# A change to a kernel

A Trainium2 kernel in raw Bass. Each change is traced through the code before it is run; then its result is given, and at the end why.

## The inputs

From the reference program:

~~~python
D_MODEL = 2048
BATCH = 1
SEQ = 256
DEPTH = 2
GRID_W = 64
CTX_LEN = 256
Q_BLOCK = 128
ROPE_THETA = 10000.0
EPS = 1e-6
ALPHA = (2 * DEPTH) ** 0.25
BETA = (8 * DEPTH) ** -0.25
N_EVEN = (DEPTH + 1) // 2
N_ODD = DEPTH // 2
CONV_WIDTH = D_MODEL // 2
CONV_SIZE = 3
MLA_HEADS = D_MODEL // 256
MLA_Q_RANK = 512
MLA_KV_RANK = 512
MLA_NOPE = 128
MLA_ROPE = 64
MLA_V = 128
MIX_EVEN = CONV_WIDTH + MLA_HEADS * MLA_V
EVEN_IN = 3 * CONV_WIDTH + MLA_Q_RANK + MLA_KV_RANK + MLA_ROPE + MIX_EVEN
GQA_HEAD_DIM = 128
GQA_HEADS = D_MODEL // GQA_HEAD_DIM
GQA_KV_HEADS = GQA_HEADS // 4
GQA_GROUP = GQA_HEADS // GQA_KV_HEADS
MIX_ODD = GQA_HEADS * GQA_HEAD_DIM
ODD_IN = MIX_ODD + 2 * GQA_KV_HEADS * GQA_HEAD_DIM + MIX_ODD
D_MIX = D_MODEL
GLA_W = D_MIX // 4
GDN_W = D_MIX // 4
DIFF_W = D_MIX // 2
GLA_HEADS = 4
GLA_DV = GLA_W // GLA_HEADS
GLA_DK = GLA_DV // 2
GLA_RANK = 16
GLA_TAU = 16.0
GDN_HEADS = 4
GDN_D = GDN_W // GDN_HEADS
CONV_K = 4
DIFF_HEADS = 4
CHUNK = 64
def setup_inputs(seed=0):
    out = dict(first_inputs(seed))
    for name, value in second_inputs(seed + 1).items():
        if name != "x":
            out[name + "_2"] = value
    return out
def setup_inputs(seed=0):
    import zlib
    import numpy as np
    out = dict(_drawn_inputs(seed))
    spreads = {}
    factors = {'ctx': 8.0,
     'c_ctx': 3.923,
     'b_mod': 8.0,
     'a_q_norm': 8.0,
     'a_w_qb': 8.0,
     'a_kv_norm': 8.0,
     'a_w_kvb': 3.843,
     'c_q_norm': 8.0,
     'c_k_norm': 8.0,
     'norm_w_2': 3.267,
     'b_ada_2': 3.562,
     'gla_b_lr_2': 8.0,
     'gla_norm_w_2': 8.0,
     'gdn_norm_w_2': 6.489,
     'diff_q_norm_w_2': 8.0,
     'diff_k_norm_w_2': 8.0,
     'diff_norm_w_2': 7.708}
    for name, (base, spread) in spreads.items():
        noise = np.random.default_rng([zlib.crc32(name.encode()), seed]).standard_normal(out[name].shape)
        drawn = base * np.exp(spread * noise) if base else spread * noise
        out[name] = __import__('jax').numpy.asarray(drawn.astype(out[name].dtype))
    for name, factor in factors.items():
        out[name] = (out[name] * factor).astype(out[name].dtype)
    return out
~~~

## The kernel

This version passes the check below. Parts that the changes do not touch are left out, as marked.

~~~python
from contextlib import ExitStack, contextmanager
import numpy as np
import concourse.bass as bass
from concourse import mybir
ALU = mybir.AluOpType
ACT = mybir.ActivationFunctionType
F32 = mybir.dt.float32
F32R = mybir.dt.float32r
I32 = mybir.dt.int32
U32 = mybir.dt.uint32
AX = mybir.AxisListType
P = 128
D = 2048
KT = D // P
SEQ = 256
CTX = 256
T = SEQ + CTX
DEPTH = 2
GRID_W = 64
EPS = 1e-6
ALPHA = (2 * DEPTH) ** 0.25
CONV_W = D // 2
CT = CONV_W // P
RANK = 512
RT = RANK // P
MLA_H = 8
ROPE_D = 64
MLA_DQ = P + ROPE_D
GQA_H = 16
GQA_KV = 4
GLA_H = 4
GLA_DK = 64
GLA_TAU = 16.0
GLR = 16
GDN_H = 4
DIFF_H = 4
CHUNK = 64
NCH = SEQ // CHUNK
LAM_INIT = [0.8 - 0.6 * float(np.exp(-0.3 * l)) for l in range(DEPTH)]
BW = 256
LEAD = 2
RAW, HALF = 4, 3
SHIFT_SCALE = 16
A_TILES = 49
X_PIECES, X_PIECE = 8, 1024
PHASES = [("ac_in", A_TILES), ("ax_in", A_TILES), ("ac_out", 16), ("ax_out", 16), ("cc_in", 8), ("cx_in", 40),
          ("c_out", 16), ("s_in2", 60), ("s_out2", 16), ("s_in3", 60), ("s_out3", 16)]
FIRST = {}
_b = 0
for _name, _n in PHASES:
    FIRST[_name] = (_b, _n)
    _b += _n
TILES = _b
class Tile:
    def __init__(self, q):
        self.q = q
        self.slot, self.up, self.bank = q % RAW, q % HALF, q % 2
        self.fill = 16 * (q // RAW + 1)
        self.split = self.done = q + 1
        self.uses = q // 2 + 1
        self.reuse = q - RAW + 1
def tile_of(phase, j):
    return Tile(FIRST[phase][0] + j)
VALUE_TILES = {"cc_in": range(4, 8), "cx_in": range(4, 8), "s_in2": [4, 5, 6, 7] + list(range(44, 52)),
               "s_in3": [4, 5, 6, 7] + list(range(44, 52))}
VALUE_NO = {}
for _name, _js in VALUE_TILES.items():
    for _j in _js:
        VALUE_NO[FIRST[_name][0] + _j] = len(VALUE_NO)
MOD_BLOCKS = [(0, j) for j in range(16, 24)] + [(1, j) for j in range(16)] + [(1, j) for j in range(16, 24)] + \
             [(2, j) for j in range(24)] + [(3, j) for j in range(24)]
GEMV_BLOCKS = 24
GEMV_UNITS = 8 * GEMV_BLOCKS
POOL_BLOCKS = MOD_BLOCKS[GEMV_BLOCKS:]
POOL_UNITS = 4 * len(POOL_BLOCKS)
# ... lines 76 to 86 stand in the diff
        tiles += [q] * (by(q) - len(tiles))
    assert len(tiles) == total
    return tiles
GEMV_TILE, POOL_TILE = unit_tiles(gemv_units_by, GEMV_UNITS), unit_tiles(pool_units_by, POOL_UNITS)
GEMV_AT, GEMV_COLS_AT, MOD_COLS_AT = {}, {}, {}
for _m in range(GEMV_UNITS):
    GEMV_AT.setdefault(max(GEMV_TILE[_m] - 2, 1), []).append(_m)
for _n in range(GEMV_BLOCKS):
    GEMV_COLS_AT[max(GEMV_TILE[8 * _n + 7] - 2, 1) + 1] = _n
for _p in range(len(POOL_BLOCKS)):
    _q = POOL_TILE[4 * _p + 3] - 1
    while _q in MOD_COLS_AT or _q in VALUE_NO or _q + 1 in GEMV_COLS_AT:
        _q += 1
    MOD_COLS_AT[_q] = _p
def own_bank(q):
    return any(FIRST[n][0] <= q < FIRST[n][0] + FIRST[n][1]
               for n in ("ac_out", "ax_out", "cc_in", "c_out", "s_out2", "s_out3"))
def columns_before(phase):
    return sum(q + 1 < FIRST[phase][0] for q in MOD_COLS_AT)
ROWS = {}
for _tile, _items in enumerate([
    [("b_mod", 96)],
    [("b_ada_2", 96), ("ln_g", 32)],
    [("ln_b", 32), ("norm_w_2", 32), ("a_q_norm", 4), ("a_kv_norm", 4), ("a_conv_w", 24),
     ("diff_lambda_2", 8), ("c_q_norm", 1), ("c_k_norm", 1), ("gla_norm_w_2", 2), ("gdn_norm_w_2", 2)],
    [("gdn_conv_w_2", 96), ("diff_q_norm_w_2", 2), ("diff_k_norm_w_2", 2), ("diff_norm_w_2", 4),
     ("gla_b_lr_2", 4)],
]):
    _at = _tile * P
    for _name, _n in _items:
        ROWS[_name] = (_at, _n)
        _at += _n
ROW_TILES = 4
def shape_constants():
    eye = np.eye(P, dtype=np.float32)
    def rotation(dim, group):
        r = np.zeros((P, P), np.float32)
        for g in range(0, dim, group):
            for i in range(group // 2):
                r[g + i, g + group // 2 + i] = -1.0
                r[g + group // 2 + i, g + i] = 1.0
        return r.T
    def tables(dim):
        rows, cols = np.arange(SEQ) // GRID_W, np.arange(SEQ) % GRID_W
        half = dim // 4
        inv = np.float32(10000.0) ** (-np.arange(half, dtype=np.float32) / np.float32(half))
        ang = np.zeros((P, SEQ), np.float32)
        for g, pos in enumerate((rows, cols)):
            a = pos.astype(np.float32)[None, :] * inv[:, None]
            ang[g * 2 * half:g * 2 * half + half] = a
            ang[g * 2 * half + half:(g + 1) * 2 * half] = a
        return np.cos(ang).astype(np.float32), np.sin(ang).astype(np.float32)
    s, c = np.arange(P)[:, None], np.arange(P)[None, :]
    same = (s // CHUNK) == (c // CHUNK)
    parts = {
        "ident": eye,
        "rot64": rotation(P, ROPE_D // 2),
        "rot128g": rotation(P, P // 2),
        "rot128": rotation(P, P),
        "incl": (same & (s <= c)).astype(np.float32),
        "causal": np.where(c <= s, 0.0, -1e30).astype(np.float32),
    }
    for lev in range(6):
        m = 1 << lev
        parts[f"level{lev}"] = ((s // (2 * m) == c // (2 * m)) & (s % (2 * m) < m) & (c % (2 * m) >= m)).astype(np.float32)
    parts["pick"] = np.zeros((P, 16), np.float32)
    parts["pick"][:, 7] = 1.0
    parts["keep"] = np.tile((np.arange(SEQ) % CHUNK != 0).astype(np.float32), (P, 1))
    parts["cos64"], parts["sin64"] = tables(ROPE_D)
    for table in (parts["cos64"], parts["sin64"]):
        table[ROPE_D:, 0:P] = table[0:ROPE_D, P:SEQ]
    parts["cos128"], parts["sin128"] = tables(P)
    parts["group_sum"] = (np.arange(P)[:, None] % 32 == np.arange(3)[None, :]).astype(np.float32)
    half = P // 2
    inv = np.float32(10000.0) ** (-np.arange(half, dtype=np.float32) / np.float32(half))
    parts["inv_freq"] = np.concatenate([inv, inv])[:, None].astype(np.float32)
# ... lines 163 to 180 left out
class Both:
    def __init__(self, *paces):
        self.paces = paces
    def upto(self, slot):
        for pace in self.paces:
            pace.upto(slot)
class Pace:
    def __init__(self, gen):
        self.gen = gen
        self.due = next(gen, None)
    def upto(self, slot):
        while self.due is not None and self.due <= slot:
            self.due = next(self.gen, None)
# ... lines 194 to 308 left out
def build(nc, io, out):
    with ExitStack() as ctx:
# ... lines 311 to 316 left out
        with ExitStack() as first:
            X, H, M, S, ring, E = [first.enter_context(nc.sbuf_tensor(name, shape, F32)) for name, shape in big]
# ... lines 319 to 536 left out
        X_STEPS = {"a_in": 0, "ac_out": 16, "ax_out": 20, "cc_in": 24, "cx_in": 28, "c_out": 32, "s_in2": 36,
                   "s_out2": 40, "s_in3": 44, "s_out3": 48}
# ... lines 539 to 669 left out
        def _(act):
# ... lines 671 to 780 left out
            for s, phase in enumerate(("ac_in", "ax_in")):
# ... lines 782 to 807 left out
                chain = Pace(mla(s))
                for j in range(A_TILES):
# ... lines 810 to 817 left out
                    chain.upto(2 * j)
                    if q0 + j + 1 in GEMV_COLS_AT:
                        gemv_rows_out(GEMV_COLS_AT[q0 + j + 1])
                    chain.upto(2 * j + 1)
                read_a(A_TILES - 1)
                chain.upto(1000)
# ... lines 824 to 850 left out
            for phase, chain in (("ac_out", Pace(turn_y())), ("ax_out", Pace(norm(0, XH, H_hi)))):
                for j in range(16):
# ... lines 853 to 857 left out
                    chain.upto(2 * j + 1)
                chain.upto(1000)
            def read_kv(phase, j):
                tl = tile_of(phase, j)
                first = SEQ if phase == "cc_in" else 0
                if j < 4:
                    result(tl, K1[:, j, first:first + SEQ])
# ... lines 865 to 870 left out
            chain = Pace(norm(1, X256, M2))
            for j in range(8):
# ... lines 873 to 875 left out
                chain.upto(2 * j)
                values_kv("cc_in", j - 1)
                chain.upto(2 * j + 1)
            read_kv("cc_in", 7)
            chain.upto(1000)
            def gqa():
                AS = AG
                def after_v(name):
                    act.wait_ge(VG.sem, VG.at(name))
                def after_p(name):
                    act.wait_ge(PG.sem, PG.at(name))
                yield 9
                results_read(act, "cx_in", 2, 3)
                AS.done(act.activation(sq_k1, K1, ACT.Square), "ksq")
                yield 10
                after_v("kms")
                AS.done(act.activation(krow, krow, ACT.Sqrt), "kroot")
                def q_squares(g):
                    if g >= 2:
                        after_p(f"qsum{g - 2}")
                    results_read(act, "cx_in", 10 + 4 * g, 11 + 4 * g)
                    AS.done(act.activation(sq_q1[g % 2], M2[:, 4 * g:4 * g + 4, :], ACT.Square), f"qsq{g}")
                for n in range(34):
                    if n < 32 and n % 8 == 0:
                        g = n // 8
                        if g == 0:
                            yield unit_slot(n) - 3
                            after_v("kd")
                            q_squares(0)
                        yield unit_slot(n) - 2
                        after_v(f"qms{g}")
                        sc = small[:, 32 + 8 * (g % 2):40 + 8 * (g % 2)]
                        AS.done(act.activation(sc, sc, ACT.Sqrt), f"qroot{g}")
                        yield unit_slot(n) - 1
                    yield unit_slot(n)
                    if n < 32:
                        after_v(f"nm{n}")
                        sc = 32 + 8 * (n // 8 % 2) + 4 * (n % 2) + n // 2 % 4
                        AS.done(act.activation(Pm1[n % 2], G[2 + n % 2][:, :], ACT.Exp, bias=small[:, 8 + n % 8:9 + n % 8],
                                               scale=small[:, sc:sc + 1], accum_out=small[:, 16 + n % 8:17 + n % 8]), f"e{n}")
                    if 1 <= n < 33:
                        after_p(f"t{n - 1}")
                        AS.done(act.activation(PT1[(n - 1) % 2], A[0][:, :], ACT.Copy), f"c{n - 1}")
                    if n >= 2 and n % 2:
                        hd = (n - 2) // 2
                        after_p(f"v{n - 2}")
                        AS.done(act.activation(XH[:, hd, :], A[1 + hd % 2][:, 0:SEQ], ACT.Copy), f"o{hd}")
                    if n in SQUARES_AT:
                        q_squares(SQUARES_AT[n])
            def read_c(j):
                tl = tile_of("cx_in", j)
                if j < 8:
                    read_kv("cx_in", j)
                elif j < 24:
                    result(tl, M2[:, j - 8, :])
                else:
                    act.wait_ge(gate1_used, j - 24 + 1)
                    result(tl, gt1[j % 2], P, ACT.Silu)
            def round_y(i):
                round_part(X_STEPS["c_out"] + i, quarter(HR2, i), quarter(XH, i))
            chain = Pace(gqa())
            for j in range(40):
                if j:
                    read_c(j - 1)
                upper(FIRST["cx_in"][0] + j + LEAD)
                chain.upto(2 * j)
                if j == 0:
                    values_kv("cc_in", 7)
                values_kv("cx_in", j - 1)
                if j in (30, 34, 38):
                    round_y((j - 30) // 4)
                chain.upto(2 * j + 1)
            read_c(39)
            chain.upto(1000)
            round_y(3)
            act.wait_ge(AG.sem, AG.at("e31"))
            for i in range(DEPTH):
                act.dma_start(lr_w[:, i * SEQ:(i + 1) * SEQ], io["gla_w_lr_2"][i]).then_inc(extras_in, 16)
            act.dma_start(S[:, 0:SEQ].bitcast(I32), io["positions_2"].partition_broadcast(P).rearrange("q a t -> q (a t)"))\
               .then_inc(extras_in, 16)
            for j in range(16):
# ... lines 957 to 963 stand in the diff
            A2 = AN[2]
            for i in range(4):
                act.wait_ge(VN[2].sem, VN[2].at(f"cen{i}"))
                A2.done(act.activation(quarter(H_hi, i), quarter(X256, i), ACT.Square), f"sq{i}")
            act.wait_ge(PN[2].sem, PN[2].at("var_part"))
            A2.done(act.activation(rstd, A[1][:, 0:SEQ], ACT.Copy), "var_kept")
            act.wait_ge(VN[2].sem, VN[2].at("ve"))
            A2.done(act.activation(rstd, rstd, ACT.Sqrt), "rt")
            for i in range(4):
                act.wait_ge(VN[2].sem, VN[2].at(f"xn{i}"))
                for k in (4 * i + 2, 4 * i + 3):
                    ins = act.activation(X256[:, k, :], X256[:, k, :], ACT.Identity, bias=prm("ln_b", KT + k),
                                         scale=prm("ln_g", KT + k))
                    if k % 4 == 2:
                        a.mark(ins)
                A2.done(ins, f"xa{i}")
                act.wait_ge(A2.sem, A2.did)
                act.wait_ge(VN[2].sem, VN[2].at(f"xd{i}"))
                if i == 0:
                    act.wait_ge(PN[2].sem, PN[2].at("var"))
                A2.done(act.activation(quarter(H_hi, i), quarter(X256, i), ACT.Square), f"xs{i}")
            act.wait_ge(PN[2].sem, PN[2].at("ms_part"))
            A2.done(act.activation(rstd, A[2][:, 0:SEQ], ACT.Copy), "ms_kept")
            def after_v(name, l):
                act.wait_ge(dve_step, VS.at(name, l))
            def after_p(name, l):
                act.wait_ge(pe_step, PS.at(name, l))
            def take_root(name, ap):
                act.wait_ge(root_in, root(name))
                act.activation(ap, ap, ACT.Sqrt).then_inc(root_out, 1)
            for l in (2, 3):
                ph = f"s_in{l}"
                at = MOD_AT[l]
                take_root(f"norm{l}", S[:, 0:SEQ])
                for i in range(4):
                    act.wait_ge(h_norm, 4 * (l - 2) + i + 1)
                    for k in range(4 * i + 1, 4 * i + 4):
                        a.mark(act.activation(SLO[:, k, :], SLO[:, k, :], ACT.Identity, bias=mod[:, at + k:at + k + 1],
                                              scale=mod[:, at + KT + k:at + KT + k + 1]))
                    a.settle()
                    round_part(X_STEPS[ph] + i, quarter(HR256, i), quarter(SLO, i))
                def mixers():
                    L = l - 2
                    yield SLOT["nsplit"]
                    act.wait_ge(narrow2_in, 32 * (L + 1))
                    act.activation(n_up, n_raw, ACT.Copy).then_inc(n_hi, 1)
                    yield SLOT["narrow"]
                    after_p("narrow", l)
                    AS.done(act.activation(nrow, G[2][0:24, 0:SEQ], ACT.Copy), "nrow")
                    yield SLOT["lr"]
                    after_p("lr", l)
                    AS.done(act.activation(small[:, 52:54], A[2][:, 0:2], ACT.Exp), "lam_exp")
                    after_v("gla_nz", l)
                    a(act.activation(gla["n"], gla["n"], ACT.Exp))
                    AS.done(act.activation(gla["n"], gla["n"], ACT.Ln, bias=1.0), "gla_ln")
                    yield SLOT["gla_cs"]
                    after_v("gla_cs", l)
                    act.activation(gla["eb"], gla["cs"], ACT.Exp, scale=1.0 / GLA_TAU)
                    act.activation(gla["enb"], gla["cs"], ACT.Exp, scale=-1.0 / GLA_TAU)
                    AS.done(act.activation(gla["df"], gla["df"], ACT.Exp, scale=1.0 / GLA_TAU), "gla_exp")
                    yield SLOT["gla_att"]
                    after_p("gla_ktt", l)
                    AS.done(act.activation(gla["ktT"], A[2][:, :], ACT.Copy), "gla_ktt_out")
                    yield SLOT["gla_o"]
                    after_p("gla_o", l)
                    for i in range(2):
                        act.activation(gla["o"][:, i, :], G[2 + i][:, :], ACT.Copy).then_inc(a_own, 1)
                    a.note(a_own, a.value(a_own) + 2)
                    a.settle()
                    AS.done(act.activation(gla["sq"], gla["o"], ACT.Square), "gla_sq")
                    yield SLOT["gla_rs"]
                    take_root(f"gla{l}", gla["row"])
                    yield SLOT["gdn_row"]
                    after_v("gdn_nz", l)
                    act.activation(gd["ea"], gdn_par[:, l - 2:l - 1], ACT.Exp)
                    act.activation(gd["eb"], db_row, ACT.Exp, scale=-1.0)
# ... lines 1040 to 1153 left out
                chain = Pace(mixers())
                for j in range(60):
# ... lines 1156 to 1158 left out
                    chain.upto(2 * j)
# ... lines 1160 to 1162 left out
                    chain.upto(2 * j + 1)
                chain.upto(1000)
# ... lines 1165 to 1190 left out
        def _(v):
# ... lines 1192 to 1351 left out
            for s, phase in enumerate(("ac_in", "ax_in")):
# ... lines 1353 to 1371 left out
                chain = Pace(mla(s))
                for j in range(A_TILES):
# ... lines 1374 to 1376 left out
                    chain.upto(2 * j)
                    lower(q0 + j + LEAD)
                    chain.upto(2 * j + 1)
                conv(A_TILES - 1)
                chain.upto(1000)
# ... lines 1382 to 1446 left out
            for phase, x, s, chain in (("ac_out", XH, 1, Pace(turn_y())), ("ax_out", X256, 0, Pace(norm(0, XH, H_hi)))):
                for j in range(16):
# ... lines 1449 to 1452 left out
                    chain.upto(2 * j)
                    lower(FIRST[phase][0] + j + LEAD)
                    mod_event(FIRST[phase][0] + j)
                    chain.upto(2 * j + 1)
                added(phase, 15, x, MOD_AT[0] + 2 * (2 * KT + 15) + s)
                chain.upto(1000)
            chain = Pace(norm(1, X256, M2))
            for j in range(8):
                chain.upto(2 * j)
                lower(FIRST["cc_in"][0] + j + LEAD)
                mod_event(FIRST["cc_in"][0] + j)
                chain.upto(2 * j + 1)
            chain.upto(1000)
# ... lines 1466 to 1481 left out
                after_p("ksum")
                step(VS, v.tensor_scalar(krow, A[1][:, :], 1.0 / P, EPS, ALU.mult, ALU.add), "kms")
                after_a("kroot")
                step(VS, v.reciprocal(krow, krow), "krs")
                yield 13
                after_p("kbc")
                for i in range(GQA_KV):
                    ins = v.scalar_tensor_tensor(out=K1[:, i, :], in0=K1[:, i, :], scalar=prm("c_k_norm"), in1=A[i][:, :],
                                                 op0=ALU.mult, op1=ALU.mult)
                    if i < 3:
                        V.mark(ins)
                step(VS, ins, "kn")
                yield 15
                after_p("krot")
                V.settle()
                for i in range(2):
                    V.mark(v.tensor_tensor(ktmp[:, 2 * i:2 * i + 2, :], two(G[2 + i][:, :]), cast(sg, (P, 2, SEQ)), ALU.mult))
                V(v.tensor_tensor(K1[:, :, 0:SEQ], K1[:, :, 0:SEQ], cast(cg, (P, 4, SEQ)), ALU.mult))
                step(VS, v.tensor_tensor(K1[:, :, 0:SEQ], K1[:, :, 0:SEQ], ktmp, ALU.add), "kd")
                for n in range(34):
                    hd = n // 2
                    if n < 32 and n % 8 == 0:
                        g = n // 8
                        yield unit_slot(n) - 2
                        sc = small[:, 32 + 8 * (g % 2):40 + 8 * (g % 2)]
                        after_p(f"qsum{g}")
                        step(VS, v.tensor_scalar(sc, A[3][:, BW:BW + 8], 1.0 / P, EPS, ALU.mult, ALU.add), f"qms{g}")
                        after_a(f"qroot{g}")
                        V(v.reciprocal(sc, sc))
                        step(VS, v.tensor_scalar(sc, sc, P ** -0.5, None, ALU.mult), f"qrs{g}")
                        scaled_q(hd)
                        yield unit_slot(n) - 1
                        roped_q(hd)
                    yield unit_slot(n)
                    if n < 32:
                        ahead = (hd + 1) % 4 != 0
                        after_p(f"s{n}")
                        c = n % 8
                        sc = 32 + 8 * (n // 8 % 2) + 4 * (n % 2) + hd % 4
                        V(v.reduce_max(small[:, c:c + 1], G[2 + n % 2][:, :], AX.X))
                        step(VS, v.scalar_tensor_tensor(out=small[:, 8 + c:9 + c], in0=small[:, c:c + 1], scalar=-1.0,
                                                        in1=small[:, sc:sc + 1], op0=ALU.mult, op1=ALU.mult), f"nm{n}")
                        if ahead and n % 2:
                            roped_q(hd + 1)
                        after_a(f"e{n}")
                        V(v.reciprocal(small[:, 24 + c:25 + c], small[:, 16 + c:17 + c]))
                        step(VS, v.tensor_scalar(Pm1[n % 2], Pm1[n % 2], small[:, 24 + c:25 + c], None, ALU.mult), f"p{n}")
                        if ahead and n % 2 == 0:
                            scaled_q(hd + 1)
            def gated1(j):
                if j >= 24:
                    hd = j - 24
                    results_read(v, "cx_in", j)
                    v.wait_ge(AG.sem, AG.at(f"o{hd}"))
                    v.tensor_tensor(XH[:, hd, :], XH[:, hd, :], gt1[j % 2], ALU.mult).then_inc(gate1_used, 1)
                    if hd % 4 == 3:
                        v.wait_ge(gate1_used, hd + 3)
                        v.sem_inc(x_full, 1)
            def low_y(i):
                low_part(X_STEPS["c_out"] + i, quarter(MR2, i), quarter(XH, i), quarter(HR2, i))
            chain = Pace(gqa())
            for j in range(40):
                if j < 4:
                    for k in range(4 * j, 4 * j + 4):
                        V.mark(v.tensor_scalar(X256[:, k, :], X256[:, k, :], prm("ln_g", k), prm("ln_b", k), ALU.mult, ALU.add))
                if j:
                    gated1(j - 1)
                mod_event(FIRST["cx_in"][0] + j)
                chain.upto(2 * j)
                lower(FIRST["cx_in"][0] + j + LEAD)
                if j in (30, 34, 38):
                    low_y((j - 30) // 4)
                chain.upto(2 * j + 1)
            chain.upto(1000)
            gated1(39)
            low_y(3)
            def gains(l):
# ... lines 1559 to 1579 stand in the diff
                lower(FIRST["c_out"][0] + j + LEAD)
# ... lines 1581 to 1588 stand in the diff
            results_read(v, "c_out", 14, 15)
            for i in range(4):
                xs = quarter(X256, i)
                step(V2, v.tensor_tensor(xs, xs, cast(A[0][:, SEQ:2 * SEQ], (P, 4, SEQ)), ALU.subtract), f"cen{i}")
            v.wait_ge(PN[2].sem, PN[2].at("var"))
            step(V2, v.tensor_scalar(rstd, A[1][:, SEQ:2 * SEQ], 1.0, EPS, ALU.mult, ALU.add), "ve")
            v.wait_ge(AN[2].sem, AN[2].at("rt"))
            V(v.reciprocal(rstd, rstd))
            for i in range(4):
                xs = quarter(X256, i)
                step(V2, v.tensor_tensor(xs, xs, cast(rstd, (P, 4, SEQ)), ALU.mult), f"xn{i}")
                V.settle()
                for k in (4 * i, 4 * i + 1):
                    ins = v.tensor_scalar(X256[:, k, :], X256[:, k, :], prm("ln_g", KT + k), prm("ln_b", KT + k),
                                          ALU.mult, ALU.add)
                    if k % 4 == 0:
                        V.mark(ins)
                step(V2, ins, f"xd{i}")
            def after_a(name, l):
                v.wait_ge(act_step, AS.at(name, l))
            def after_p(name, l):
                v.wait_ge(pe_step, PS.at(name, l))
            def ask_root(name, out_ap, in_ap, scale, eps=EPS):
                V(v.tensor_scalar(out_ap, in_ap, scale, eps, ALU.mult, ALU.add), root_in)
                v.wait_ge(root_out, root(name))
            v.wait_ge(ang_done, 2)
            for l in (2, 3):
                L = l - 2
                at = MOD_AT[l]
                if l == 2:
                    v.wait_ge(PN[2].sem, PN[2].at("ms"))
                    v.wait_ge(AN[2].sem, AN[2].at("xs3"))
                else:
                    v.wait_ge(ln_sq_used, 1)
                ask_root(f"norm{l}", S[:, 0:SEQ], A[4 - l][:, SEQ:2 * SEQ], 1.0)
                V(v.reciprocal(S[:, 0:SEQ], S[:, 0:SEQ]))
                for i in range(5):
                    if i < 4:
                        V(v.tensor_tensor(quarter(SLO, i), quarter(X256, i), cast(S[:, 0:SEQ], (P, 4, SEQ)), ALU.mult), h_norm)
                        k = 4 * i
                        v.tensor_scalar(SLO[:, k, :], SLO[:, k, :], mod[:, at + KT + k:at + KT + k + 1],
                                        mod[:, at + k:at + k + 1], ALU.mult, ALU.add).then_inc(x_full, 1)
                    if i:
                        low_part(X_STEPS[f"s_in{l}"] + i - 1, quarter(SLOR, i - 1), quarter(SLO, i - 1), quarter(HR256, i - 1))
                V(v.memset(DC[:, :, 0:3], 0.0))
                v.wait_ge(late_in, 32)
                ph = f"s_in{l}"
                def head_rows(no, name, rows, bank, scale, more=None, eps=EPS):
                    v.wait_ge(row_sum, no)
                    ask_root(name, rows, bank, scale, eps)
                    if more is not None:
                        V(v.reciprocal(rows, rows))
                        V(v.tensor_scalar(rows, rows, more, None, ALU.mult), row_rstd)
                    else:
                        V(v.reciprocal(rows, rows), row_rstd)
                def minor(col):
                    return col.rearrange("p (h a) -> p h a", a=1).broadcast_to((P, 4, P))
                def mixers():
                    no = 5 * L
                    yield SLOT["nsplit"]
                    v.wait_ge(n_hi, L + 1)
                    v.tensor_tensor(n_low, n_raw, n_up.bitcast(F32), ALU.subtract).then_inc(n_lo, 1)
                    yield SLOT["lr"]
                    lv = ROWS["diff_lambda_2"][0] + 4 * L
                    step(VS, v.tensor_tensor(small[:, 50:52], pcol[:, lv:lv + 4:2], pcol[:, lv + 1:lv + 4:2], ALU.mult), "lam", l)
                    after_p("lr", l)
                    V.mark(v.tensor_copy(dadb, A[0][0:GDN_H, :]))
                    z, n, cs = gla["z"], gla["n"], gla["cs"]
                    for p in range(2):
                        V(v.tensor_scalar(z[:, p * SEQ:(p + 1) * SEQ], A[1][:, p * SEQ:(p + 1) * SEQ],
                                          prm("gla_b_lr_2", 2 * L + p), None, ALU.add))
                    step(VS, v.scalar_tensor_tensor(out=n, in0=z, scalar=-1.0, in1=z, op0=ALU.mult, op1=ALU.min), "gla_nz", l)
                    V(v.tensor_scalar(z, z, 0.0, None, ALU.min))
                    yield SLOT["gla_cs"]
                    after_a("gla_ln", l)
                    V(v.tensor_tensor(z, z, n, ALU.subtract))
                    for p in range(2):
# ... lines 1666 to 1893 left out
                        after_a(f"exp{u}", l)
                        V(v.reciprocal(small[:, c + 6:c + 8], small[:, c + 4:c + 6]))
                        V(v.tensor_scalar(small[:, c + 7:c + 8], small[:, c + 7:c + 8], small[:, 55:56], -1.0,
                                          ALU.mult, ALU.mult))
                        pp = df["P"][u % 2]
                        V(v.tensor_scalar(pp[:, 0, 0:n], pp[:, 0, 0:n], small[:, c + 6:c + 7], None, ALU.mult))
                        step(VS, v.scalar_tensor_tensor(out=pp[:, 0, 0:n], in0=pp[:, 1, 0:n], scalar=small[:, c + 7:c + 8],
                                                    in1=pp[:, 0, 0:n], op0=ALU.mult, op1=ALU.add), f"p{u}", l)
                    for u in range(9):
                        yield SLOT["attn"] + u
                        if u < 8:
                            top2(u)
                        if u:
                            combine(u - 1)
                    yield SLOT["diff_o"] + 1
                    head_rows(no + 5, f"diff{l}", df["rows8"], A[3][:, 0:SEQ], 1.0 / (2 * P),
                              more=1.0 - LAM_INIT[L])
                    yield SLOT["diff_obc"]
                    after_p("diff_obc", l)
                    o4 = df["o"].rearrange("p (h t) c -> p h t c", t=2)
                    for t in range(2):
                        for i in range(2):
                            V.mark(v.scalar_tensor_tensor(out=o4[:, 2 * i:2 * i + 2, t, :], in0=A_heads[:, 2 * i:2 * i + 2, :],
                                                          scalar=prm("diff_norm_w_2", 2 * L + t),
                                                          in1=o4[:, 2 * i:2 * i + 2, t, :], op0=ALU.mult, op1=ALU.mult))
                    V.settle()
                def conv(j):
                    results_read(v, ph, 8 + j)
                    if 12 * L + j >= 2:
                        v.wait_ge(conv_out, 12 * L + j - 1)
                    for tap in range(4):
                        w = prm("gdn_conv_w_2", 48 * L + 12 * tap + j)
                        src = DC[:, j, tap:tap + SEQ]
                        if tap == 0:
                            V(v.tensor_scalar(CA[:, j % 2, :], src, w, None, ALU.mult))
                        else:
                            ins = v.scalar_tensor_tensor(out=CA[:, j % 2, :], in0=src, scalar=w, in1=CA[:, j % 2, :],
                                                         op0=ALU.mult, op1=ALU.add)
                            if tap == 3:
                                ins.then_inc(conv_in, 1)
                            else:
                                V(ins)
                def attention_out(i):
                    ins = v.tensor_tensor(XH[:, 8 + 4 * i:12 + 4 * i, :], XH[:, 8 + 4 * i:12 + 4 * i, :],
                                          df["o"][:, 4 * i:4 * i + 4, :], ALU.mult)
                    if i == 0:
                        V(ins)
                    else:
                        step(VS, ins, "diff_m", l)
                        V.settle()
                    v.sem_inc(x_full, 1)
                def gated(g):
                    results_read(v, ph, 36 + g)
                    v.tensor_tensor(XH[:, g, :], XH[:, g, :], gt[g % 2], ALU.mult).then_inc(gate_used, 1)
                chain = Pace(mixers())
                for j in range(60):
                    if 37 <= j < 45:
                        gated(j - 37)
                    mod_event(FIRST[ph][0] + j)
                    chain.upto(2 * j)
                    lower(FIRST[ph][0] + j + LEAD)
                    if 10 <= j < 22:
                        conv(j - 10)
                    chain.upto(2 * j + 1)
                    if j == 57:
                        chain.upto(1000)
                        v.wait_ge(gate_used, 8 * (L + 1) + 2)
                        v.sem_inc(x_full, 2)
                        results_read(v, ph, 54, 55)
                        attention_out(0)
                for i in range(4):
                    low_part(X_STEPS[f"s_out{l}"] + i, quarter(MR256, i), quarter(XH, i), quarter(HR256, i))
                    if i == 0:
                        results_read(v, ph, 58, 59)
                        attention_out(1)
                for j in range(16):
                    if j:
# ... lines 1971 to 1977 stand in the diff
        @block.tensor
        def _(pe):
            pe.wait_ge(const_in, 48)
            pe.wait_ge(crow_in, 48)
            pe.transpose(A[1][:, 0:3 * KT], crow, ident[0:3 * KT, 0:3 * KT]).then_inc(crow_t, 1)
            pe.wait_ge(rows_in, 16 * len(ROWS))
            for t in range(ROW_TILES):
                ins = pe.transpose(A[0][:, t * P:(t + 1) * P], prow[:, t, :], ident)
            ins.then_inc(par_t, 1)
            pe.wait_ge(act_ready, 3)
            pe.wait_ge(g_own, 3)
            def grouped_columns(bank, at, rows, signal):
                for t in range(2):
                    ins = pe.matmul(bank[:, at + 3 * t:at + 3 * t + 3], rows[:, t * P:(t + 1) * P], con("group_sum"),
                                    start=True, stop=True)
                ins.then_inc(signal, 1)
            for b in range(SHIFT_SCALE):
                pe.wait_ge(first_full[b % 4], 16 * (b // 4 + 1))
                if b >= 2:
                    pe.wait_ge(first_rows, b - 1)
                for k in range(KT):
                    o = 32 * (k % 4)
                    ins = pe.matmul(G[2 * (b % 2)][o:o + 32, 0:BW], act_in[:, k, :], wide(b % 4)[:, k, :],
                                    start=(k < 4), stop=(k >= KT - 4))
                ins.then_inc(first_done, 1)
                pe.wait_ge(first_rows, b + 1)
                if b >= 2:
                    pe.wait_ge(first_used, b - 1)
                grouped_columns(A[2 + b % 2], 0, mod_rows[b % 2], first_cols)
                if b == 1:
                    pe.wait_ge(x_in, 32)
                    pe.wait_ge(par_c, 1)
                    for k in range(KT):
                        if k >= 2:
                            pe.wait_ge(x_c, k - 1)
                        for t in range(4):
                            ins = pe.transpose(A[k % 2][:, t * P:(t + 1) * P], xrow[:, t, k * P:(k + 1) * P], ident)
                        ins.then_inc(x_t, 1)
            def gemv_units(units):
                for m in units:
                    n, u = divmod(m, 8)
                    pe.wait_ge(gemv_full[m % 3], 16 * (m // 3 + 1))
                    if u == 0:
                        if n == 0:
                            pe.wait_ge(first_used, SHIFT_SCALE)
                        else:
                            pe.wait_ge(gemv_rows, n)
                    for i in range(2):
                        k = 2 * u + i
                        o = 32 * (k % 4)
                        ins = pe.matmul(A[3][o:o + 32, 0:BW], act_in[:, k, :], gemv_unit(m)[:, i, :],
                                        start=(k < 4), stop=(k >= KT - 4), skip_group_check=True)
                    ins.then_inc(gemv_used, 1)
            def after_first_half(q):
                if q in GEMV_COLS_AT:
                    n, tl = GEMV_COLS_AT[q], Tile(q - 1)
                    pe.wait_ge(gemv_rows, n + 1)
                    pe.wait_ge(bank_free[tl.bank], tl.uses + 1)
                    grouped_columns(G[tl.bank], BW, gemv_rows_at, gemv_cols)
                gemv_units(GEMV_AT.get(q, ()))
                if q - 1 in MOD_COLS_AT:
                    p = MOD_COLS_AT[q - 1]
                    tl = Tile(q - 1)
                    pe.wait_ge(pool_used, 4 * p + 4)
                    if own_bank(q):
                        bank = A[3]
                        pe.wait_ge(pool_out, p)
                    else:
                        bank = G[tl.bank]
                        pe.wait_ge(bank_free[tl.bank], tl.uses + 1)
                    for t in range(2):
                        ins = pe.transpose(bank[:, t * P:(t + 1) * P], mod_rows[p % 2][:, t * P:(t + 1) * P], ident)
                    ins.then_inc(pool_cols, 1)
                if q - 1 in VALUE_NO:
                    tl = Tile(q - 1)
                    pe.wait_ge(bank_free[tl.bank], tl.uses + 1)
# ... lines 2054 to 2057 left out
            def value_source(q):
                if q < FIRST["s_in2"][0]:
                    phase = "cc_in" if q < FIRST["cx_in"][0] else "cx_in"
                    return vtmp1[(q - FIRST[phase][0]) % 2]
                phase = "s_in2" if q < FIRST["s_in3"][0] else "s_in3"
# ... lines 2063 to 2086 left out
            def product(phase, hi, lo, x_no, chain=None):
                for j in range(FIRST[phase][1]):
                    q = FIRST[phase][0] + j
                    for half in range(2):
# ... lines 2091 to 2093 left out
                        if chain is not None:
                            chain.upto(2 * j + half)
                if chain is not None:
                    chain.upto(1000)
# ... lines 2098 to 2186 left out
            product("ac_in", HR256, HR2, lambda k: X_STEPS["a_in"] + 2 * (k // 2) + 1, Pace(mla(0)))
            pe.wait_ge(x_lo, X_STEPS["a_in"] + KT)
            product("ax_in", MR256, MR2, None, Pace(mla(1)))
# ... lines 2190 to 2211 left out
            def four_sums(bank, four, first, last):
                for g in range(4):
                    ins = pe.matmul(bank[32 * g:32 * g + 32, 0:SEQ], mean[:, 0:32], four[:, g, :], start=first, stop=last,
# ... lines 2215 to 2224 left out
            product("ac_out", HR256, HR2, quarters("ac_out"), Pace(sums(0, "ac_out", XH, A[0])))
            product("ax_out", MR256, MR2, quarters("ax_out"),
                    Both(Pace(norm(0, XH, H_hi)), Pace(sums(1, "ax_out", X256, A[2]))))
            product("cc_in", HR2, XHR, quarters("cc_in"), Pace(norm(1, X256, M2)))
# ... lines 2229 to 2307 left out
            product("cx_in", HR256, MR256, quarters("cx_in"), Pace(gqa()))
            product("c_out", HR2, MR2, quarters("c_out"), Pace(sums(2, "c_out", X256, A[0])))
# ... lines 2310 to 2348 left out
            for l in (2, 3):
# ... lines 2350 to 2603 left out
                product(ph, HR256, SLOR, quarters(ph), Pace(mixers()))
                product(f"s_out{l}", HR256, MR256, quarters(f"s_out{l}"), Pace(sums_out() if l == 2 else turn_out()))
# ... lines 2606 to 2625 left out
~~~

## The check

Each version is built for the chip and then run in the instruction-level simulator with its race detector on. The run must end, and the outputs must be finite and agree with the reference within bounds. A version can fail by a data race, a semaphore race, a deadlock, NaN or inf, wrong values, a read of memory that it has not written, or a refusal by the build. The simulator fills memory that was never written with NaN and refuses most reads of bytes that still belong to an earlier tile.

## Change 1, to the kernel above

~~~diff
--- before.py
+++ after.py
@@ -76,11 +76,11 @@
 def gemv_units_by(q):
     begin = [10 + 11 * n // 3 for n in range(GEMV_BLOCKS + 1)]
     return sum(min(8, max(0, -(-8 * (q + 1 - a) // (b - a)))) for a, b in zip(begin, begin[1:]))
-PAUSED = [FIRST[_name][0] + _j for _name in ("s_in2", "s_in3") for _j in [*range(-4, 2), *range(9, 25)]]
+PAUSED = [FIRST[_name][0] + _j for _name in ("s_in2", "s_in3") for _j in [*range(10, 23), *range(42, 48)]]
 def pool_units_by(q):
     first = max(0, min(q, 97) - 7)
     working = max(0, q - 97) - sum(97 < p <= q for p in PAUSED)
-    return min(POOL_UNITS, first + 18 * working // 25)
+    return min(POOL_UNITS, first + 7 * working // 10)
 def unit_tiles(by, total):
     tiles = []
     for q in range(TILES):
@@ -957,7 +957,7 @@
                 upper(FIRST["c_out"][0] + j + LEAD)
                 if j == 12:
                     keep_part(A[0], 3)
-                if j == 7:
+                if j == 11:
                     act.wait_ge(ang_ready, 1)
                     act.activation(con("cos64"), con("cos64"), ACT.Sin).then_inc(ang_done, 1)
                     act.activation(con("sin64"), con("sin64"), ACT.Sin).then_inc(ang_done, 1)
@@ -1559,21 +1559,27 @@
                 nw, at = ROWS["norm_w_2"][0] + KT * (l - 2), MOD_AT[l]
                 V(v.tensor_tensor(mod[:, at + KT:at + 2 * KT], mod[:, at + KT:at + 2 * KT], pcol[:, nw:nw + KT], ALU.mult))
             def angles():
+                yield 5
                 v.wait_ge(extras_in, 16 * 5)
                 v.wait_ge(late_in, 32)
                 ang, turns, cosa = S[:, 256:512], S[:, 512:768], cosd
                 V(v.tensor_copy(ang, S[:, 0:SEQ].bitcast(I32)))
                 V(v.tensor_scalar(ang, ang, con("inv_freq"), None, ALU.mult))
+                yield 6
                 big = 1.5 * 2.0 ** 23
                 V(v.tensor_scalar(turns, ang, float(1 / (2 * np.pi)), big, ALU.mult, ALU.add))
                 V(v.tensor_scalar(turns, turns, big, None, ALU.subtract))
+                yield 7
                 for part in TWO_PI:
                     V(v.scalar_tensor_tensor(out=ang, in0=turns, scalar=-part, in1=ang, op0=ALU.mult, op1=ALU.add))
+                yield 8
                 V(v.tensor_scalar(sind, ang, PI_IN, -PI_IN, ALU.min, ALU.max))
                 V(v.tensor_scalar(ang, ang, float(np.pi / 2), None, ALU.add))
                 V(v.tensor_scalar(turns, ang, float(np.pi), -float(2 * np.pi), ALU.is_gt, ALU.mult))
+                yield 9
                 V(v.tensor_tensor(ang, ang, turns, ALU.add))
                 V(v.tensor_scalar(cosa, ang, PI_IN, -PI_IN, ALU.min, ALU.max), ang_ready)
+            turning = Pace(angles())
             for j in range(16):
                 if j:
                     added("c_out", j - 1, X256, MOD_AT[1] + 2 * (2 * KT + j - 1))
@@ -1581,8 +1587,7 @@
                 mod_event(FIRST["c_out"][0] + j)
                 if j == 4:
                     gains(2)
-                if j == 5:
-                    angles()
+                turning.upto(j)
             added("c_out", 15, X256, MOD_AT[1] + 2 * (2 * KT + 15))
             V2 = VN[2]
             v.wait_ge(PN[2].sem, PN[2].at("mu"))
@@ -1971,7 +1976,7 @@
                         added(f"s_out{l}", j - 1, X256, MOD_AT[l] + 2 * KT + j - 1)
                     lower(FIRST[f"s_out{l}"][0] + j + LEAD)
                     mod_event(FIRST[f"s_out{l}"][0] + j)
-                    if l == 2 and j == 11:
+                    if l == 2 and j == 13:
                         gains(3)
                 added(f"s_out{l}", 15, X256, MOD_AT[l] + 2 * KT + 15)
                 results_read(v, f"s_out{l}", 14, 15)
~~~

### Trace

1. The hunks in order:
 - `PAUSED`: 22 tiles per `s_in` phase become 19. The pool rate goes from `18 * working // 25` to `7 * working // 10`. This moves `POOL_TILE` and `MOD_COLS_AT`, and with them the waits on `pool_used`, `pool_cols` and `pool_out`, the choice between `A[3]` and `G[bank]`, and the time at which `mod` is filled.
 - ScalarE, `c_out`: the `ang_ready` wait and the two Sin activations move from j 7 to j 11.
 - VectorE: `angles()` becomes a generator yielding 5 to 9, held in `turning`. It touches `S[:, 256:768]`, `cosd` and `sind`.
 - VectorE loop: `turning.upto(j)` replaces the call at j 5.
 - VectorE, `s_out2`: `gains(3)` moves from j 11 to j 13.

2. Phase bases: `ac_out` 98, `ax_out` 114, `cc_in` 130, `cx_in` 138, `c_out` 178, `s_in2` 194, `s_out2` 254, `s_in3` 270, `s_out3` 330, `TILES` 346. `MOD_BLOCKS` has 80 entries, so `POOL_BLOCKS` has 56 and `POOL_UNITS` is 224. New pauses are 204..216, 236..241, 280..292 and 312..317.

3. Does the new rate reach 224, as `assert len(tiles) == total` requires? For q of 97 or more, `first` is 90, so 134 more are needed. 7*191//10 is 133 and 7*192//10 is 134. With 38 pauses passed, q = 97 + 192 + 38 = 327. The old formula gives 97 + 187 + 44 = 328. The count is nondecreasing and capped, so the assert holds.

4. The events for block p, with need 4p-86 and w = ceil(10*need/7):
 - p 22 to 27: 99, 105, 111, 116, 122, 128.
 - p 28: w 38, q 135, start 134. Tiles 134..137 are in `VALUE_NO`, so it moves to 138.
 - p 29: w 43, q 140, event 139. Events 138 and 139 are neighbours.
 - p 30 to 35: 146 (after value tile 145), 151, 156, 162, 168, 174.
 - p 36 to 40: 179, 185, 191, 196, 202.
 - p 41 to 45: 221, 227, 232, 246 (244 is a value tile), 250.
 - p 46 to 50: 255, 261, 267, 273, 278.
 - p 51 to 55: 297, 303, 308, 322 (320 is a value tile), 326.
 Blocks before 22 depend on `first` alone and keep their events.

5. Do the neighbours 138 and 139 deadlock or collide? For 138 the transpose follows the first half of tile 139 into `G[0]`; for 139 it follows tile 140 into `G[1]`. The banks differ, and the rows are `mod_rows[0]` and `mod_rows[1]`.
 TensorE waits for `pool_used` of 116 and then 120, scheduled by tiles 135 and 140. If VectorE blocks in `mod_event(139)` at `cx_in` j 1, `lower(140)` was already issued at j 0. ScalarE reads tile 138 through `read_c(0)` at j 1, with no printed need for `lower(140)`. At j 1 `lower(140)` has been issued. The old schedule also had an event at 138 (p 29, w 42). No cycle appears.
 The wait that holds tile 140's first half off `G[0]` until the columns are read stands in lines left out of `product`.

6. Is `A[3]` free at the changed own-bank events? `own_bank(q)` is true for q = 180, 186 and 192 in `c_out` and q = 262 and 268 in `s_out2`. Each waits `pool_out` >= p, so the preceding columns are out. The printed `c_out` statistics use `A[0]`, `A[1]` and `A[2]`; gqa's `A[3][:, BW:BW+8]` belongs to `cx_in`, which VectorE has finished by then (`chain.upto(1000)`).
 q = 268 is new late in `s_out2`. The printed later read for layer 3 is `A[4-l]`, that is `A[1]`. The body of `sums_out` is left out, so only its printed consumers can be tested; none names `A[3]` there. The earlier `A[3]` use for `diff{l}` rows ends before `s_out2`, since the mixers are drained at j 57.

7. New events in formerly paused tiles are 191 (q 192 lies in the old 190..195 pause), and 196 shortly after it. Event 196 uses `G[0]` after `bank_free` for tile 196, and `s_in2` value tiles begin at 198, so the value transpose does not meet it. Event 202 existed before the change as well. Whether Pool has conflicting work around 190..195 stands in left-out lines; the verdict does not lean on it.

8. Are the modulation columns ready for their readers?
 - `gains(2)` at tile 182 needs blocks (2, 8..15), p 16..23, the last event at 105.
 - The layer 2 gates, p 24..31, end at 151, ahead of 254.
 - `gains(3)` reads `mod[:, at + KT:at + 2 * KT]`, blocks (3, 8..15), p 40..47. The last has event 261, transposed in tile 262. `gains(3)` now runs at j 13, tile 267, after `mod_event(267)`. Even a one-tile delay in `mod_event` leaves five tiles.
 - `s_in3` shifts, p 32..39, end at 196. The layer 3 gates, p 48..55, end at event 326 and TensorE tile 327, ahead of `added("s_out3", ...)` after 330.
 A second scaling is not introduced: p 48 arrives at 267 or 268 but is a gate block, outside the scale columns.

9. Does `turning` emit everything, in order? `Pace.__init__` advances to `yield 5`, which precedes the waits, so nothing is issued early. `upto(5)` runs waits, copy and frequency; 6 the turn count; 7 the reduction; 8 the clamp, the shift by pi/2 and `is_gt`; 9 the final add and clamp with `ang_ready`. `next(gen, None)` then ends it. `upto(15)` finds nothing left, so `ang_ready` rises exactly once.

10. Are the split sections ordered on VectorE? The Trainium skill's VectorE page warns that the DRAIN does not make a same-engine read after write safe and that a semaphore is needed. Every operation still goes through `V(...)`, in the same relative order, and no `V.mark` was introduced. In the printed code `V.mark(...)` is in places followed by `V.settle()`, while plain `V(...)` directly feeds dependents, as in `V(v.reciprocal(sc, sc))` followed by a use of `sc`. The inserted calls `added`, `lower` and `mod_event` name `X256`, tile halves and `mod`.

11. Can `S[:, 256:768]` be overwritten while it lives from j 5 to j 9? The ScalarE DMA writes only `S[:, 0:SEQ]`, and its arrival is covered by `extras_in` >= 80 before the copy. The next writer of these bytes is `conv(j)` in `s_in2`, into `CA`, later in the VectorE program. The final rows in `cosd` and `sind` are read by Sin after `ang_ready`; VectorE passes `ang_done` >= 2 before layer 2. The same bytes were written in this phase before, only earlier.

12. Can the Sin wait hang? ScalarE at j 11 has issued `upper` through tile 178+13. VectorE reaching j 9 needs `added` of tile 8, `lower` of tile 11 and events 179 and 185, hence TensorE through about tile 9 or 10. All the needed `upper` work precedes the ScalarE wait. `keep_part(A[0], 3)` stands at j 12, after the wait, and nothing in VectorE's j 9 section names it. The wait is met. Sin then completes before `ang_done` is consumed, after `c_out`.

13. Weighing: the arithmetic, readiness, generator and cross-engine waits all close. The riskiest new accesses are `A[3]` at q 268, closed as far as printed by `pe.wait_ge(pool_out, p)`, and the adjacent events 138 and 139, closed by separate banks and `bank_free`. The longer-lived angle scratch is closed by `V(...)` ordering. The residual doubt is Pool's hidden program in newly active tiles. The change reads as a rescheduling that should keep the values and finish cleanly.

Verdict before the run: it passes the check (chance of passing: 83 in 100).

### Result

The version passed the check.

## Why change 1 passed

A near version deadlocked:

~~~text
DeadlockException: Deadlock detected!
simulate(): machine quiescent with 18 timeline(s) still parked — deadlock:
  core 0 I-1212: parked on SemWait { wait: SyncWait { sync_type: semaphore, id: 111, ant_name: Some("tile_done"), wait_mode: sem_ge_imm, wait_value: Some(189), wait_reg: None }, receive_overhead_ns: 0 }
  core 0 I-22871: parked on SemWait { wait: SyncWait { sync_type: semaphore, id: 101, ant_name: Some("w_lo"), wait_mode: sem_ge_imm, wait_value: Some(189), wait_reg: None }, receive_overhead_ns: 12 }
[cut]
~~~

From that version to this one:

~~~diff
--- before.py
+++ after.py
@@ -958,5 +958,5 @@
                 if j == 12:
                     keep_part(A[0], 3)
-                if j == 7:
+                if j == 11:
                     act.wait_ge(ang_ready, 1)
                     act.activation(con("cos64"), con("cos64"), ACT.Sin).then_inc(ang_done, 1)
~~~

The pass is most easily lost at the two Sin activations, where ScalarE waits for `ang_ready`. That increment now comes from the code after `yield 9`, so VectorE gives it at j 9, after `lower` of tile 178 + 9 + 2 = 189 (`LEAD` is 2). ScalarE must therefore have issued `upper` of 189 before it waits. `if j == 11:` ensures it: by then `upper` has been issued through 191.

The near version kept `if j == 7:`, with `upper` issued only through 187. VectorE at j 8 calls `lower` of 188, whose upper half ScalarE makes only at j 8, behind its wait. VectorE never reaches j 9, and `ang_ready` never rises.

The message fits. `w_lo` 189 is the `split` value of tile 188 (`q + 1`), the lower half that never came; `tile_done` 189 is that tile's `done`. That `lower` needs `upper` of its tile is likely, since both bodies are left out, and the waiter on `w_lo` is likely TensorE; the message names no engine. The original `j == 7` was safe because `angles()` ran whole at j 5, after `lower` of 185.

The rule comes from the code: a wait must not stand before work, on the same engine, that its signaller needs.

On a chip. No chip run of this version is shown, and a pass in the simulator leaves that open.

The trace in hindsight. The forecast was right. Step 12 decided it: `upper` through 191 before the wait, `lower` only to 189. It rests on the left-out bodies of `upper` and `lower`.
False words in step 12: "TensorE through about tile 9 or 10"; `added("c_out", j - 1, ...)` at j 9 needs only tile 8, that is 186.
Step 13 ranks `A[3]` at q 268 and events 138 and 139 as riskiest; the near run shows that the `ang_ready` wait was.
Step 6 is incomplete: q 112, 123 and 129 are also own-bank events that moved. Step 7's list is incomplete too: event 267 is also new in a formerly paused tile (q 268 lies in the old 266..271 pause).
Steps 5, 6 and 7 lean on left-out lines for `G[0]`, `sums_out` and Pool. The pass settles those doubts in the simulator only. Recounted, the event list in step 4 holds.

To carry over. When a computation is spread over later loop slots, recount every wait on its completion: by that wait, the waiting engine must have issued all the look-ahead work (here `upper` of j + `LEAD`) that the signalling engine needs to reach its last slot.
